# A change to a kernel

A Trainium2 kernel in raw Bass. Each change is traced through the code before it is run; then its result is given, and at the end why.

## The inputs

From the reference program:

~~~python
D_MODEL = 1024
BATCH = 1
SEQ = 256
DEPTH = 2
GRID_W = 64
N_BRANCH = 4
BRANCH_W = 256
HEAD_DIM = 64
ATT_HEADS = 4
ATT_KV_HEADS = 2
ATT_BLOCK = 128
ROPE_THETA = 10000.0
QK_EPS = 1e-6
RW_HEADS = 4
RW_DECAY_LORA = 64
RW_A_LORA = 64
RW_G_LORA = 128
RW_GN_EPS = 64e-5
RW_SIZES = (BRANCH_W, BRANCH_W, BRANCH_W, RW_DECAY_LORA, RW_DECAY_LORA, RW_A_LORA, RW_G_LORA)
RW_COLS = sum(RW_SIZES)
S5_GROUP = 16
S5_GROUPS = BRANCH_W // S5_GROUP
S5_STATE = 64
ML_HEADS = 4
ML_CHUNK = 64
ML_CONV_W = 5
IN_SIZES = (ATT_HEADS * HEAD_DIM, ATT_KV_HEADS * HEAD_DIM, ATT_KV_HEADS * HEAD_DIM, RW_COLS, BRANCH_W,
            2 * BRANCH_W, BRANCH_W, 2 * ML_HEADS, 2 * ML_HEADS, BRANCH_W)
IN_COLS = sum(IN_SIZES)
D_FF = 2816
N_EXPERTS = 8
TOP_K = 2
D_FF_EXPERT = 3584
N_DENSE = (DEPTH + 1) // 2
N_MOE = DEPTH // 2
ALPHA = (2 * DEPTH) ** 0.25
BETA = (8 * DEPTH) ** -0.25
LN_EPS = 1e-5
kernel_name = 'hybrid_gated_parallel_encoder'
~~~

The reference program's inputs, by name, type and shape:

~~~text
x: float32 [1, 256, 1024]
w_in: float32 [2, 1024, 2896]
b_in: float32 [2, 2896]
att_gq: float32 [2, 64]
att_gk: float32 [2, 64]
rw_mix: float32 [2, 2, 1088]
rw_w0: float32 [2, 2, 256]
rw_w2: float32 [2, 2, 64, 256]
rw_a0: float32 [2, 256]
rw_a2: float32 [2, 64, 256]
rw_g2: float32 [2, 128, 256]
rw_kk: float32 [2, 256]
rw_ka: float32 [2, 256]
rw_rk: float32 [2, 4, 64]
rw_ln_g: float32 [2, 256]
rw_ln_b: float32 [2, 256]
s5_lam_re: float32 [2, 2, 16, 64]
s5_lam_im: float32 [2, 2, 16, 64]
s5_log_dt: float32 [2, 2, 16]
s5_b_re: float32 [2, 16, 64, 16]
s5_b_im: float32 [2, 16, 64, 16]
s5_c_re: float32 [2, 2, 16, 16, 64]
s5_c_im: float32 [2, 2, 16, 16, 64]
s5_d: float32 [2, 256]
s5_glu_w: float32 [2, 256, 256]
s5_glu_b: float32 [2, 256]
ml_conv_w: float32 [2, 5, 512]
ml_conv_b: float32 [2, 512]
ml_ib: float32 [2, 2, 4]
ml_fb: float32 [2, 2, 4]
w_gate: float32 [2, 4, 1024, 1024]
b_gate: float32 [2, 4, 1024]
w_branch: float32 [2, 4, 256, 1024]
w_out: float32 [2, 1024, 1024]
ln1_g: float32 [2, 1024]
ln1_b: float32 [2, 1024]
ffn_w1: float32 [1, 1024, 2816]
ffn_w3: float32 [1, 1024, 2816]
ffn_w2: float32 [1, 2816, 1024]
moe_router: float32 [1, 1024, 8]
moe_w1: float32 [1, 8, 1024, 3584]
moe_w3: float32 [1, 8, 1024, 3584]
moe_w2: float32 [1, 8, 3584, 1024]
ln2_g: float32 [2, 1024]
ln2_b: float32 [2, 1024]
~~~

## The kernel

This version passes the check below. Parts that the changes do not touch are left out, as marked.

~~~python
from contextlib import ExitStack
import numpy as np
import concourse.bass as bass
from concourse import mybir
from concourse.alu_op_type import AluOpType as ALU
F32 = mybir.dt.float32
I32 = mybir.dt.int32
U32 = mybir.dt.uint32
ACT = mybir.ActivationFunctionType
AX = mybir.AxisListType.X
P = 128
T = 256
TT = T // P
D = 1024
KT = D // P
DEPTH = 2
W = 256
NBR = 4
HD = 64
# ... lines 20 to 22 left out
NE = 8
# ... lines 24 to 26 left out
CAP = 88
# ... lines 28 to 45 left out
STRIP = 64
# ... lines 47 to 124 left out
def encoder(nc, A):
    with ExitStack() as ctx:
        def sb(name, shape, dt=F32):
            return ctx.enter_context(nc.sbuf_tensor(name, shape, dt))
        def sem(name):
            return ctx.enter_context(nc.semaphore(name))
        banks = [ctx.enter_context(nc.psum_tensor(f"bank{i}", [P, 512], F32)) for i in range(8)]
        RB = 6
        ring = sb("ring", [P, RING, UNIT])
        x_tok = sb("x_tok", [P, TT, D])
        xT = sb("xT", [P, KT, T])
# ... lines 136 to 143 left out
        ln_cols = sb("ln_cols", [P, 2 * DEPTH, 2, KT])
# ... lines 145 to 158 left out
        def C(name, k=0, n=None):
            at, m = CO[name]
            return cst[:, at + k:at + (m if n is None else k + n)]
# ... lines 162 to 164 left out
        def M(name, k=0, n=None):
            at, m = PM[name]
            return pm[:, at + k:at + (m if n is None else k + n)]
        ident = C("ident")
        EPS6, EPSG, EPSL, HALFPI = (C("eps", k, 1) for k in range(4))
        S = {n: sem(n) for n in (
            "bank_filled", "act_freed", "dve_freed", "act_step", "dve_step", "x_lo_loaded", "x_hi_loaded", "w0_loaded", "early_loaded", "cst_loaded", "pv_loaded", "pm_loaded", "pv2_loaded", "pm2_loaded",
            "lnp_loaded", "ln_cols_loaded", "xT_ready", "xT_ready_dve", "p_ready", "pads_zeroed", "unit_used", "stored",
            "at_qg", "at_sq", "at_rs", "at_qr", "at_v", "at_max", "at_exp", "at_p", "at_pT", "at_done",
            "rw_params", "rw_scaled", "rw_shift", "rw_th", "rw_tg", "rw_sg", "rw_ta", "rw_tw", "rw_gate", "rw_kk",
            "rw_sq", "rw_ss", "rw_bonus", "rw_V", "rw_cum", "rw_exp", "rw_feat", "rw_tok", "rw_M", "rw_CT", "rw_P",
# ... lines 176 to 194 left out
            def step(ins, name=None, hold=True):
                name = name or own
                inc(ins, name)
                if hold:
                    eng.wait_ge(S[name], issued[name])
# ... lines 200 to 276 left out
        ml_vt = area(16160, TT, 4, HD + 1)
        ml_S = area(13088, 2, 2, T)
        ml_E, ml_W = area(14112, 2, 2, T), area(15136, 2, 2, T)
        ml_h, ml_so, ml_dn = area(17184, TT, W), area(3328, 2, T), area(17696, 8)
        mg_t, mg_t0 = area(18816, 512), area(3840, 512)
        merged = x_tok.rearrange("p a d -> p (a d)").rearrange("p (k t) -> p k t", k=KT)
# ... lines 283 to 299 left out
        ln_bs, ln_mv, ln_rstd = area(11264, TT, 2, 6), area(11288, TT, 2), area(11292, TT)
        ff_sl, ff_h = area(11300, 2, T), area(11812, 4, T)
        xg, xg_next = area(12836, KT, CAP), area(13604, KT, CAP)
        ys_part, x_cols = area(14372, 2 * P), area(14628, TT, 2 * P)
        ys = area(12836, D)
        sel, selw, selwT = area(15396, TT, CAP), area(18640, TT, P), area(15780, T)
        ro = area(16036, 40, 16)
        logitsT = area(16800, T)
        CAPP = 96
        yT = area(17100, 2, KT, CAPP)
        z_sum = xT.rearrange("p k t -> p (k t)").rearrange("p (a d) -> p a d", a=TT)
        nine = [area(16676 + 20 * k, TT, NE + 2) for k in range(3)]
        rank9, choice9, weight9 = (a[:, :, 0:NE + 1] for a in nine)
        def resid(doubled):
            return C("resid", P * doubled, P)
        def wait_xT(eng, call, tt, kt):
            if kt % 4 == 0 and not tt:
                eng.wait_ge(S["xT_ready"], 4 * (call - 1) + kt // 4 + 1)
            elif kt % 2 == 0 and tt:
                name, value = ("xT_ready", 4 * (call - 1) + 3) if kt < 4 else ("xT_ready_dve", 2 * (call - 1) + 1)
                eng.wait_ge(S[name], value + kt % 4 // 2)
        FILL_GATES = {0: (0, 3), 1: (1, 0), 2: (1, 1), 3: (1, 2), 4: (1, 3)}
        ROWS_LEVEL, TOKENS_LEVEL = 3, (1, 2)
        S5_BU_AT, S5_READ_AT, S5_ANGLE_AT = 1, {6: 0, 8: 1, 10: 2}, {1: 0, 3: 1, 5: 2, 7: 3}
# ... lines 324 to 329 stand in the diff
        ex_slot, ex_loaded = [], []
        for m in range(EX_RING):
            if m < len(extra):
                ex_slot.append(extra[m])
# ... lines 334 to 339 left out
        def _(pe):
            releases = {}
            def open_bank(name, release, count=None, bank=None):
                n = len(jobs)
                releases[release] = count or releases.get(release, 0) + 1
                if bank is None:
# ... lines 346 to 348 left out
                job_at[name] = n % RB if bank is None else bank
                unfilled.append(name)
                return banks[job_at[name]]
# ... lines 352 to 361 left out
            def transposed_x(call, ready, beside):
                for tt in range(TT):
                    for hf in range(2):
                        ready(tt, hf)
                        if tt and hf:
                            b = open_bank(("xT", call, tt, hf), "xT_ready_dve", 2 * call)
                        else:
                            b = open_bank(("xT", call, tt, hf), "xT_ready", 4 * (call - 1) + (4 if tt else hf + 1))
                        for k in range(4):
                            last = nc.tensor.transpose(b[:, k * P:(k + 1) * P],
                                                       x_tok[:, tt, (4 * hf + k) * P:(4 * hf + k + 1) * P], ident)
                        fill(last, ("xT", call, tt, hf))
                    if tt == 0:
                        beside(0, range(0, 4))
                beside(0, range(4, KT))
                beside(1, range(KT))
            def project_first(tt, kts):
                w = unit_wait(pe, ("in", 1, 0))
                if tt == 0 and kts[0] == 0:
                    open_bank(("in", 1, 0), "p_ready", bank=6)
                for kt in kts:
                    wait_xT(pe, 2, tt, kt)
                    for j in range(2):
                        last = mm(banks[6][:, j * T + tt * P:j * T + (tt + 1) * P], w[:, j, kt * P:(kt + 1) * P],
                                  xT[:, kt, tt * P:(tt + 1) * P], start=(tt == kt == j == 0), stop=(kt == KT - 1),
                                  skip_group_check=True)
# ... lines 388 to 390 left out
            def hidden_first(tt, kts):
                u0 = first_ff[0]
                for i in range(2):
                    if tt == 0 and kts[0] == 0:
                        pe.wait_ge(slot_loaded[i], 16 * slot_uses(u0 + i))
                    for g in range(2):
                        for kt in kts:
                            if i == g == 0:
                                wait_xT(pe, 1, tt, kt)
                            last = mm(banks[6 + i][:, g * T + tt * P:g * T + (tt + 1) * P],
                                      ring[:, i, (g * KT + kt) * P:(g * KT + kt + 1) * P],
                                      xT[:, kt, tt * P:(tt + 1) * P], start=(tt == kt == g == 0), stop=(kt == KT - 1),
                                      skip_group_check=True)
                    if tt:
                        last.then_inc(S["h_filled"], 1)
            def route_first(tt, kts):
                if tt == 0 and kts[0] == 0:
# ... lines 408 to 421 stand in the diff
                for k, (j0, n) in list(enumerate(IN_UNITS))[L:]:
                    if j:
                        w = unit_wait(pe, ("in", L, k))
                    else:
                        pe.wait_ge(S["w0_loaded"], 16)
                        w = stream[units["in", L, k]][2]
                    for i in range(n):
# ... lines 429 to 432 left out
                        for kt in range(KT):
                            if j == 0 and kt % 4 == 0:
                                pe.wait_ge(S[("x_lo_loaded", "x_hi_loaded")[kt // 4]], 16)
                            last = mm(b[:, (j % 2) * T:(j % 2 + 1) * T], w[:, i, kt * P:(kt + 1) * P], xT[:, kt, :],
                                      start=(kt == 0), stop=(kt == KT - 1))
# ... lines 438 to 449 left out
            def head_means(L):
                pe.wait_ge(S["at_sq"], L + 1)
                b = open_bank(("ms", L, 0), "act_freed")
                fill(mm(b[:, :], C("mean64"), at_sq[:, 0:2, :].rearrange("p a b -> p (a b)"), start=True, stop=True))
                b = open_bank(("ms", L, 1), "act_freed")
                fill(mm(b[:, 0:T], C("mean64"), at_sq[:, 2, :], start=True, stop=True))
            def rotations(L):
                pe.wait_ge(S["at_qg"], L + 1)
                b = open_bank(("rot", L, 0), "dve_freed")
                fill(mm(b[:, :], C("rot"), at_qg[:, 0:2, :].rearrange("p a b -> p (a b)"), start=True, stop=True))
                b = open_bank(("rot", L, 1), "dve_freed")
                fill(mm(b[:, 0:T], C("rot"), at_qg[:, 2, :], start=True, stop=True))
                b = open_bank(("v", L), "at_v")
                for tt in range(TT):
# ... lines 464 to 639 left out
            def s5_read(L, n):
                d, half = n // 2, n % 2
# ... lines 642 to 644 left out
                for k in range(4):
                    for i in range(4):
                        col = (0, 1, 2, 2)[k]
                        last = mm(banks[6 + half][32 * i:32 * i + 32, 0:T],
                                  s5_cc[:, col, (d * S5T + half * 4 + i) * 32:(d * S5T + half * 4 + i + 1) * 32],
                                  s5_pr[k][:, i, :], start=(d == 0 and k == 0), stop=(d == 1 and k == 3),
                                  skip_group_check=True)
# ... lines 652 to 745 left out
            def out_projection(L):
# ... lines 747 to 751 left out
                for u in range(4):
# ... lines 753 to 756 left out
                    for c, k in order:
                        kt = 2 * u + c
                        last = mm(b[k][:, :], merged[:, kt, (k // 2) * P:(k // 2 + 1) * P],
                                  w[:, c, (k % 2) * 512:(k % 2 + 1) * 512], start=False, stop=(kt == KT - 1),
                                  skip_group_check=True)
                        if kt == KT - 1:
# ... lines 763 to 769 left out
            def h_products(w, bank):
                for g in range(2):
                    for kt in range(KT):
                        last = mm(bank[:, g * T:(g + 1) * T], w[:, (g * KT + kt) * P:(g * KT + kt + 1) * P],
                                  xT[:, kt, :], start=(kt == 0), stop=(kt == KT - 1))
                last.then_inc(S["h_filled"], 1)
            def dense():
# ... lines 777 to 780 left out
                def hidden(s, i):
                    pe.wait_ge(slot_loaded[i], 16 * (u0 // RING + 1) + (s - i) * 4)
                    pe.wait_ge(S["h_ready"], s - 1)
                    h_products(ring[:, i, :], banks[6 + i % 2])
                def down(s, i, last_step=False):
                    pe.wait_ge(S["h_ready"], s + 1)
                    for k in range(4):
                        last = mm(banks[2 + k][:, :], ff_h[:, i, (k // 2) * P:(k // 2 + 1) * P],
                                  ring[:, i, 2 * D + (k % 2) * 512:2 * D + (k % 2 + 1) * 512],
                                  start=False, stop=last_step, skip_group_check=True)
# ... lines 791 to 794 left out
                for k in range(4):
                    residual(banks[2 + k], k // 2, k % 2, False)
                down(0, 0)
                with pe.Fori(0, FF_STEPS - 2, 4) as s:
                    for i in range(4):
                        hidden(s + i + 2, (i + 2) % 4)
                        down(s + i + 1, (i + 1) % 4)
                down(FF_STEPS - 1, (FF_STEPS - 1) % 4, True)
                issued["unit_used"] += FF_STEPS
# ... lines 804 to 811 stand in the diff
                mm(b[:, NE:2 * NE], C("ones"), ro[:, 0, 0:NE], start=True, stop=False)
# ... lines 813 to 830 stand in the diff
                    return last
                def turn(bank, at, src):
                    for c in range(0, P, STRIP):
                        last = mm(bank[c:c + STRIP, at:at + P], src[:, c:c + STRIP], ident, start=True, stop=True)
                    return last
                def block(it, at, n):
                    loads = pe.snap(at * 16)
                    steps = pe.snap(at * EX_RING)
                    def hidden(s):
# ... lines 840 to 842 left out
                        strips(ex_slot[s], xg, banks[HIDDEN_BANK[s]], n)
                    def down(s):
                        pe.wait_ge(S["h_ready"], steps + (h0 + s + 1))
                        for dt in range(KT):
                            for c in range(0, P, STRIP):
                                o = 2 * D + dt * P + c
                                last = mm(banks[2 + dt // 4][c:c + STRIP, dt % 4 * CAP:dt % 4 * CAP + n],
                                          ex_slot[s][:, o:o + STRIP], ACTIVE_H[:, s, 0:n],
                                          start=(s == 0 and dt % 4 == 0), stop=(s == EX_RING - 1),
                                          skip_group_check=True)
# ... lines 853 to 856 left out
                    pe.wait_ge(S["y_part"], at + 1)
# ... lines 858 to 864 left out
                    pe.wait_ge(S["sel_ready"], it + 2)
                    pe.wait_ge(S["xs_staged"], at + 1)
                    for i in range(2):
                        last = gather(banks[7], i * CAP, lambda tt, c: x_cols[:, tt, i * P + c:i * P + c + STRIP])
# ... lines 869 to 871 left out
                    for tt in range(TT):
                        for c in range(0, P, STRIP):
                            last = mm(banks[5][c:c + STRIP, tt * 2 * P:(tt + 1) * 2 * P],
                                      selwT[0:CAP, tt * P + c:tt * P + c + STRIP], ys_part[0:CAP, :], start=True,
# ... lines 876 to 878 left out
                def turn_selw(n):
                    pe.wait_ge(S["sel_ready"], n)
                    for tt in range(TT):
                        last = turn(banks[6], tt * P, selw[:, tt, :])
# ... lines 883 to 887 left out
                            turn_selw(it + 1)
                            with pe.Fori(0, BLOCKS) as b:
                                block(it, pe.snap(it * BLOCKS + b), PLACES[first])
                turn_selw(passes * NE + 1)
# ... lines 892 to 904 stand in the diff
                                  ys[0:CAP, hf * 512:(hf + 1) * 512], start=False, stop=True, skip_group_check=True)
                    last.then_inc(S["sc_filled"], 1)
            def gather(bank, at, cols):
                for tt in range(TT):
                    for c in range(0, P, STRIP):
                        last = mm(bank[c:c + STRIP, at:at + CAP], cols(tt, c), sel[:, tt, :], start=(tt == 0),
                                  stop=(tt == 1), skip_group_check=True)
                return last
            def strips(w, rhs, bank, n):
                for g in range(2):
                    for kt in range(KT):
                        for c in range(0, P, STRIP):
                            at = (g * KT + kt) * P + c
                            last = mm(bank[c:c + STRIP, g * CAP:g * CAP + n], w[:, at:at + STRIP], rhs[:, kt, 0:n],
                                      start=(kt == 0), stop=(kt == KT - 1), skip_group_check=True)
                last.then_inc(S["h_filled"], 1)
            for L in range(DEPTH):
# ... lines 922 to 930 left out
                transposed_x(2 * L + 1, lambda tt, hf: pe.wait_ge(S["ln_z"], 4 * L + 2 * tt + hf + 1),
                             (hidden_first, route_first)[L])
                if L == 0:
                    dense()
                    assert len(jobs) % RB == 0
                    transposed_x(2, lambda tt, hf: pe.wait_ge(S["ln_z2"], 2 * tt + hf + 1), project_first)
                else:
                    router()
                    experts()
        def bank_of(eng, key):
            eng.wait_ge(S["bank_filled"], filled_at[key])
            return banks[job_at[key]]
        def two(b):
            return b[:, :].rearrange("p (a b) -> p a b", a=2)
        def flat(a):
            return a.rearrange("p a b -> p (a b)")
        @block.scalar
# ... lines 948 to 957 stand in the diff
                        if k == 3 or (tt and k == 1):
                            step(ins, "xT_ready", hold=False)
            def gate(L, br, k):
                b = bank_of(act, ("gate", L, br, k))
# ... lines 962 to 964 left out
                for q in range(2):
                    ins = f(gate_chunk(br, k)[:, q * T:(q + 1) * T], two(b)[:, q, :], ACT.Tanh, scale=0.5,
                            bias=small[:, 64 + 8 * br + 2 * k + q:65 + 8 * br + 2 * k + q])
                step(ins, "mg_gate", hold=False)
            def project(L):
                act.wait_ge(S["pads_zeroed"], L + 1)
                s5_phases(L, 0)
                for k in range((NTILE + 1) // 2):
                    b = bank_of(act, ("in", L, k))
                    for q in range(2):
                        j = 2 * k + q
                        if j < NTILE:
                            ins = f(proj[:, j, 2:2 + T], two(b)[:, q, :], ACT.Identity, bias=V("b_in", j))
# ... lines 978 to 989 left out
            def attention(L):
                act.wait_ge(S["at_qr"], L + 1)
                act.wait_ge(S["rw_params"], L + 1)
                for j in range(9):
                    ins = f(rw_sh[:, j, :], proj[:, R0 + j, 2:2 + T], ACT.Identity, scale=small[:, 32 + j:33 + j])
                step(ins, "rw_scaled")
                for n in range(4):
                    b = bank_of(act, ("score", L, n))
                    act.wait_ge(S["at_max"], 4 * L + n + 1)
                    for tt in range(TT):
                        ins = f(at_p[:, n, tt, :], two(b)[:, tt, :], ACT.Exp, bias=small[:, 4 * n + tt:4 * n + tt + 1],
                                scale=HD ** -0.5, accum_out=small[:, 4 * n + 2 + tt:4 * n + 3 + tt])
# ... lines 1002 to 1040 left out
            def rwkv(L):
# ... lines 1042 to 1051 left out
                for d in range(2):
                    b = bank_of(act, ("rww", L, d))
                    for q in range(2):
                        ins = f(rw_cex[:, 2 * d + q, :], two(b)[:, q, :], ACT.Tanh, scale=0.5,
                                bias=small[:, 50 + 2 * d + q:51 + 2 * d + q])
# ... lines 1057 to 1106 left out
            def s5_angles(L, n):
# ... lines 1108 to 1112 left out
                step(f(flat(s5_sin[n % 2]), flat(s5_fr), ACT.Sin, scale=6.2831850), "s5_sin")
            def s5_end(L):
# ... lines 1115 to 1117 left out
                step(f(flat(at_rs[:, 0:2, :]), b[:, :], ACT.Ln, bias=EPS6), "act_freed")
                b = bank_of(act, ("ms", L, 1))
                step(f(at_rs[:, 2, :], b[:, 0:T], ACT.Ln, bias=EPS6), "act_freed")
                step(f(flat(at_rs), flat(at_rs), ACT.Exp, scale=-0.5), "at_rs")
# ... lines 1122 to 1124 left out
                step(f(flat(s5_g), flat(s5_g), ACT.Tanh, scale=0.7978845608028654), "s5_th")
                gate(L, 2, 1)
                b = bank_of(act, ("glu", L))
                for k in range(2):
                    ins = f(s5_u[:, k, :], two(b)[:, k, :], ACT.Tanh, scale=0.25, bias=small[:, 56 + k:57 + k])
                step(ins, "s5_glu")
            def mlstm(L):
# ... lines 1132 to 1134 left out
                for tt in range(TT):
# ... lines 1136 to 1139 left out
                step(f(flat(rw_q), b[:, :], ACT.Ln, bias=EPSG), "act_freed")
                step(f(flat(rw_q), flat(rw_q), ACT.Exp, scale=-0.5), "rw_rs")
                def scaled(h):
# ... lines 1143 to 1145 left out
                    step(f(ml_S[:, h % 2, :, :], two(b), ACT.Copy, scale=1.0 / 32), "ml_S", hold=False)
# ... lines 1147 to 1157 left out
                    gate(L, 3, h + 1)
                    weights(h + 2)
                gate(L, 3, 3)
            def norm(k, scale):
# ... lines 1162 to 1173 stand in the diff
                    act.wait_ge(S["h_ready"], before + (s - 1))
                f(ff_sl[:, i % 2, 0:n], bank[:, 0:n], ACT.Silu).then_inc(S["h_silu"], 1)
            def dense():
                for s in range(2):
                    gate_hidden(s, s, T, banks[6 + s], first=True)
                for s in range(2, FF_STEPS):
                    gate_hidden(s, s, T, banks[6 + s % 2])
                    if s == S5_TABLES_AT[0]:
                        act.wait_ge(S["pv2_loaded"], 16)
                        s5_tables(1, 0)
# ... lines 1184 to 1189 stand in the diff
                        .then_inc(S["z_init"], 1)
                act.wait_ge(S["passes_ready"], 1)
                passes = act.value_load(n_pass[0:1, 0:1], min_val=1, max_val=4)
                h0 = FF_STEPS
                with act.Fori(0, passes) as ps:
                    for e in range(NE):
# ... lines 1196 to 1198 left out
                        for s in range(EX_STEPS):
                            b = s // EX_RING
                            if s % EX_RING == 0:
                                if b or e:
                                    act.wait_ge(S["xg_gathered"], at + b)
                                nc.scalar.copy(x_cols, x_tok[:, :, 2 * P * b:2 * P * (b + 1)])\
                                    .then_inc(S["xs_staged"], 1)
                            gate_hidden(h0 + s, s, PLACES[e], banks[HIDDEN_BANK[s % EX_RING]], before=steps)
                    act.wait_ge(S["xg_gathered"], ps * (NE * BLOCKS) + NE * BLOCKS)
                act.wait_ge(S["yT_turned"], 1)
                nc.scalar.copy(ys[0:CAP, 0:512], banks[0][0:CAP, :]).then_inc(S["ys_lo"], 1)
# ... lines 1210 to 1217 left out
            for L in range(DEPTH):
# ... lines 1219 to 1229 left out
                else:
                    act.wait_ge(S["ro_diff"], 1)
                    step(f(ro[:, 4, 0:2], ro[:, 4, 0:2], ACT.Exp), "ro_exp")
# ... lines 1233 to 1235 left out
        def _(dve):
            step = stepper(dve, "dve_step")
            tt_, ts, stt, cp = (nc.vector.tensor_tensor, nc.vector.tensor_scalar, nc.vector.scalar_tensor_tensor,
# ... lines 1239 to 1516 left out
            def s5(L):
                q = lambda k: s5_q[:, k, :]
                s5_fraction(L, 0)
                for n in range(4):
                    cos, sin = s5_cos[n % 2], s5_sin[n % 2]
                    d, half = n // 2, n % 2
# ... lines 1523 to 1620 left out
            def read_xT(call):
                b = bank_of(dve, ("xT", call, 1, 1))
                for k in range(4):
                    kt = 4 + k
                    ins = ts(xT[:, kt, P:2 * P], b[:, k * P:(k + 1) * P], ln_cols[:, call - 1, 0, kt:kt + 1],
                             ln_cols[:, call - 1, 1, kt:kt + 1], ALU.mult, ALU.add)
                    if k % 2:
                        step(ins, "xT_ready_dve", hold=False)
# ... lines 1629 to 1644 left out
            def norm(k, sums, scale, name=None):
                for tt in range(TT):
# ... lines 1647 to 1649 left out
                    if k == 3:
                        dve.wait_ge(S["lnp_loaded"], 16)
                        for hf in range(2):
                            o = slice(hf * 512, (hf + 1) * 512)
                            step(stt(x_tok[:, tt, o], sums(tt, hf), ln_mv[:, tt, 0:1], ln_gb[:, 0, o], ALU.subtract,
                                     ALU.mult), hold=hf == 1)
                    dve.wait_ge(S["ln_sd"], TT * k + tt + 1)
                    step(nc.vector.reciprocal(ln_rstd[:, tt:tt + 1], ln_rstd[:, tt:tt + 1]))
                    for hf in range(2):
                        o = slice(hf * 512, (hf + 1) * 512)
                        if k == 3:
                            step(stt(x_tok[:, tt, o], x_tok[:, tt, o], ln_rstd[:, tt:tt + 1], ln_gb[:, 1, o], ALU.mult,
                                     ALU.add), "ln_done", hold=False)
                        else:
                            step(ts(x_tok[:, tt, o], sums(tt, hf), ln_mv[:, tt, 0:1], ln_rstd[:, tt:tt + 1], ALU.subtract,
                                    ALU.mult), name, hold=False)
            def gate_hidden(s, i, n, bank, before=None):
# ... lines 1667 to 1669 left out
                tt_(ff_h[:, i, 0:n], ff_sl[:, i % 2, 0:n], bank[:, n:2 * n], ALU.mult).then_inc(S["h_ready"], 1)
            def dense():
                for s in range(4):
                    gate_hidden(s, s, T, banks[6 + s % 2])
                for s in range(4, FF_STEPS):
                    gate_hidden(s, s % 4, T, banks[6 + s % 2], used_before["dense"])
# ... lines 1676 to 1683 left out
            def router():
                R = lambda k: ro[:, k, :]
                w2_ = lambda a: a.rearrange("p (t e) -> p t e", t=2)
                b = bank_of(dve, ("logits",))
                step(cp(R(1), b[:, 0:16]), "dve_freed")
                for tt in range(TT):
# ... lines 1690 to 1692 left out
                step(cp(R(3), ro_idx[:, :, :].rearrange("p a b -> p (a b)")))
                m, ix = w2_(R(2)), w2_(R(3))
                e8 = bc(C("e8"), 1, 2)
                tt_(w2_(R(6)), e8, bc(ix[:, :, 0], 2, NE), ALU.is_equal)
                step(tt_(w2_(R(7)), e8, bc(ix[:, :, 1], 2, NE), ALU.is_equal))
                step(tt_(R(0), R(6), R(7), ALU.add), "ro_done")
                step(tt_(R(4)[:, 0:2], m[:, :, 1], m[:, :, 0], ALU.subtract), "ro_diff")
                cp(choice9[:, :, 0:1], w2_(R(0))[:, :, 0:1])
                dve.wait_ge(S["ro_exp"], 1)
# ... lines 1702 to 1710 stand in the diff
                tt_(w2_(R(8)), w2_(R(6)), bc(R(5)[:, 0:2], 2, NE), ALU.mult)
                step(tt_(w2_(R(9)), w2_(R(7)), bc(R(5)[:, 2:4], 2, NE), ALU.mult))
                step(tt_(R(8), R(8), R(9), ALU.add))
            grid = lambda k: flat(ro[:, k:k + 4, :]).rearrange("p (a e) -> p a e", a=NE)
            counts, key, place = ro[:, 11, 0:NE], ro[:, 28, 0:NE], ro[:, 28, NE:2 * NE]
            at_place, scratch = grid(12), grid(16)
            in_place = ro[:, 29, 0:NE]
            def order_experts():
                step(stt(key, counts, float(NE), C("tie"), ALU.mult, ALU.add))
                step(tt_(scratch, bc(key, 1, NE), bc(key, 2, NE), ALU.is_gt))
                step(nc.vector.tensor_reduce(place, scratch, AX, ALU.add))
                step(tt_(at_place, bc(C("turn"), 2, NE), bc(place, 1, NE), ALU.is_equal))
                step(tt_(scratch, at_place, bc(counts, 1, NE), ALU.mult))
                step(nc.vector.tensor_reduce(in_place, scratch, AX, ALU.add))
            def count_passes():
                over = flat(ro[:, 20:22, :])[:, 0:3 * NE]
                step(tt_(over.rearrange("p (k e) -> p k e", k=3), bc(in_place, 1, 3),
                         C("places").rearrange("p (k e) -> p k e", k=3), ALU.is_gt))
                step(nc.vector.tensor_reduce(ro[:, 30, 0:NE], over.rearrange("p (k e) -> p e k", k=3), AX, ALU.add))
                step(nc.vector.tensor_reduce(ro[:, 31, 0:1], ro[:, 30, 0:NE], AX, ALU.max))
                step(ts(n_pass[:, :], ro[:, 31, 0:1], 1.0, None, ALU.add), "passes_ready", hold=False)
            def order_columns():
                w2_ = lambda a: a.rearrange("p (t e) -> p t e", t=2)
                big = flat(ro[:, 20:28, :]).rearrange("p (t a e) -> p t a e", t=2, a=NE)
                step(tt_(scratch, at_place, bc(C("e8"), 1, NE), ALU.mult))
                step(nc.vector.tensor_reduce(ro[:, 32, 0:NE], scratch, AX, ALU.add))
                step(cp(ex_id[:, :], ro[:, 32, 0:NE]), "ids_ready", hold=False)
                for dst, src in ((rank9, ro[:, 10, :]), (choice9, ro[:, 0, :]), (weight9, ro[:, 8, :])):
                    step(tt_(big, bc(at_place, 1, 2), bc(w2_(src), 2, NE), ALU.mult))
                    step(nc.vector.tensor_reduce(dst[:, :, 0:NE], big, AX, ALU.add))
                later = flat(ro[:, 20:23, :]).rearrange("p (t e k) -> p t e k", t=2, e=NE)
                step(tt_(later, bc(rank9[:, :, 0:NE], 3, 3),
                         bc(C("places").rearrange("p (k e) -> p e k", k=3), 1, 2), ALU.is_ge))
                step(nc.vector.tensor_reduce(w2_(ro[:, 33, :]), later, AX, ALU.add))
                step(tt_(w2_(ro[:, 33, :]), w2_(ro[:, 33, :]), bc(C("skip"), 1, 2), ALU.mult))
                step(tt_(rank9[:, :, 0:NE], rank9[:, :, 0:NE], w2_(ro[:, 33, :]), ALU.add))
                for dst in (choice9, weight9):
                    cp(dst[:, :, NE:NE + 1], dst[:, :, 0:1])
                step(ts(rank9[:, :, NE:NE + 1], rank9[:, :, 0:1], PASS, None, ALU.subtract))
            def experts():
                h0 = FF_STEPS
                def choose(e):
                    for tt in range(TT):
# ... lines 1754 to 1764 stand in the diff
                              ALU.add)
                def expert(it, e):
                    steps = dve.snap(it * EX_STEPS)
                    at = dve.snap(it * BLOCKS)
                    y = yT[:, e % 2, :, :]
                    for s in range(EX_STEPS):
                        b, i = s // EX_RING, s % EX_RING
                        bank = banks[HIDDEN_BANK[i]]
                        dve.wait_ge(S["h_silu"], steps + (h0 + s + 1))
                        if s == 1:
                            dve.wait_ge(S["selw_turned"], it + 1)
                            cp(selwT[0:CAP, :], banks[6][0:CAP, 0:T]).then_inc(S["wT_ready"], 1)
                        if s == 2:
                            choose(e + 1)
                        dve.wait_ge(S["unit_used"], steps + (used_before["experts"] + s - EX_RING + 1))
                        tt_(ACTIVE_H[:, i, 0:PLACES[e]], ff_sl[:, s % 2, 0:PLACES[e]],
                            bank[:, CAP:CAP + PLACES[e]], ALU.mult)\
                            .then_inc(S["h_ready"], 1)
                        if i < 4:
                            if s == 0:
                                dve.wait_ge(S["y_part"], at + 1)
                            for j in range(CAPP // 32):
                                ins = nc.vector.transpose(
                                    ys_part[32 * j:32 * j + 32, :].rearrange("p (n d) -> p n d", n=2)[:, :, 32 * i:32 * i + 32],
                                    yT[32 * i:32 * i + 32, 1 - e % 2, 2 * b:2 * b + 2, 32 * j:32 * j + 32])
# ... lines 1790 to 1794 left out
                        for k in range(2):
                            normed(xg_next, 2 * b + k, banks[7][:, k * CAP:(k + 1) * CAP]).then_inc(S["xg_ready"], 1)
                        if b == BLOCKS - 1:
                            dve.wait_ge(S["xg_ready"], KT * it + 2 * KT)
                            cp(flat(xg), flat(xg_next)).then_inc(S["xg_moved"], 1)
# ... lines 1800 to 1802 left out
                        tt_(z, banks[5][:, :].rearrange("p (a d) -> p a d", a=TT), z, ALU.add).then_inc(S["z_added"], 1)
                        dve.wait_ge(S["unit_used"], steps + (used_before["experts"] + s + 1))
                        if b:
                            dve.wait_ge(S["y_part"], at + b + 1)
                        for hf in range(2):
                            src = banks[2 + hf][:, 0:4 * CAP].rearrange("p (a c) -> p a c", a=4)[:, :, 0:PLACES[e]]
# ... lines 1809 to 1830 stand in the diff
                    for e in range(NE):
                        expert(dve.snap(ps * NE + e), e)
                    ts(rank9, rank9, PASS, None, ALU.subtract).then_inc(S["rank_moved"], 1)
                    dve.wait_ge(S["rank_moved"], ps + 1)
                dve.wait_ge(S["selw_turned"], passes * NE + 1)
                cp(selwT[0:CAP, :], banks[6][0:CAP, 0:T]).then_inc(S["wT_ready"], 1)
                dve.wait_ge(S["yT_turned"], 2)
                cp(ys[0:CAP, 512:D], banks[1][0:CAP, :]).then_inc(S["ys_hi"], 1)
# ... lines 1839 to 1845 left out
            for L in range(DEPTH):
# ... lines 1847 to 1851 left out
                norm(2 * L, lambda tt, hf: bank_of(dve, ("out", L, 2 * tt + hf))[:, :], 0.5, "ln_z")
                if L == 0:
                    dve.wait_ge(S["ln_cols_loaded"], 16)
                read_xT(2 * L + 1)
                if L == 0:
# ... lines 1857 to 1859 left out
                    read_xT(2)
                else:
                    router()
# ... lines 1863 to 1865 left out
        def _(sp):
# ... lines 1867 to 1873 left out
            sp.dma_start(xT[:, 0:4, :], A["xT"][:, 0:4, :]).then_inc(S["x_lo_loaded"], 16)
            sp.dma_start(first[:, 0, :], A["w_in"][0, 0]).then_inc(S["w0_loaded"], 16)
            sp.dma_start(xT[:, 4:KT, :], A["xT"][:, 4:KT, :]).then_inc(S["x_hi_loaded"], 16)
# ... lines 1877 to 1921 left out
            for n in range(2 * TT):
                tt, o = n // 2, slice((n % 2) * 512, (n % 2 + 1) * 512)
                sp.wait_ge(S["ln_done"], n + 1)
                sp.dma_start(A["out"][tt * P:(tt + 1) * P, o], x_tok[:, tt, o]).then_inc(S["stored"], 16)
            sp.wait_ge(S["stored"], 16 * 2 * TT)
        @block.gpsimd
        def _(pool):
            nc.gpsimd.memset(proj[:, :, 0:2], 0.0)
            nc.gpsimd.memset(proj[:, :, 2 + T:PITCH], 0.0).then_inc(S["pads_zeroed"], 1)
            pool.dma_start(ln_cols[:, :, :, :], A["ln_cols"]).then_inc(S["ln_cols_loaded"], 16)
# ... lines 1932 to 1961 left out
    flat = cols.reshape(-1)
# ... lines 1963 to 2055 left out
~~~

## The check

Each version is built for the chip and then run in the instruction-level simulator with its race detector on. The run must end, and the outputs must be finite and agree with the reference within bounds. A version can fail by a data race, a semaphore race, a deadlock, NaN or inf, wrong values, a read of memory that it has not written, or a refusal by the build. The simulator fills memory that was never written with NaN and refuses most reads of bytes that still belong to an earlier tile.

## Change 1, to the kernel above

~~~diff
--- before.py
+++ after.py
@@ -324,6 +324,7 @@
         S5_TABLES_AT, S5_WEIGHTS_AT = (4, 7, 12), 16
         BRANCH_DONE = [("at_done", 4), ("rw_done", 1), ("s5_done", 1), ("ml_done", 1)]
         FINAL_BANK = (4, 5, 7, 3)
+        FIRST_GATHERS = ((0, (0, 1, 2, 3)), (1, (4, 5)), (7, (6, 7)))
         BLOCKS = EX_STEPS // EX_RING
         HIDDEN_BANK, HIDDEN_LAST = (0, 1, 0, 1, 0, 1, 4), (3, 3, 2, 2, 2, 2, 7)
         ACTIVE_H = ff_h.rearrange("p a b -> p (a b)")[:, 0:EX_RING * CAP].rearrange("p (a b) -> p a b", a=EX_RING)
@@ -408,14 +409,19 @@
                     open_bank(("logits",), "dve_freed", bank=6)
                 for kt in kts:
                     wait_xT(pe, 3, tt, kt)
-                    last = mm(banks[6][:, tt * NE:(tt + 1) * NE], xT[:, kt, tt * P:(tt + 1) * P], M("router", kt * NE, NE),
-                              start=(tt == kt == 0), stop=(kt == KT - 1), skip_group_check=True)
+                    for c in range(0, P, STRIP):
+                        o = tt * P + c
+                        last = mm(banks[6][c:c + STRIP, tt * NE:(tt + 1) * NE], xT[:, kt, o:o + STRIP],
+                                  M("router", kt * NE, NE), start=(tt == kt == 0), stop=(kt == KT - 1),
+                                  skip_group_check=True)
                 if tt:
                     fill(last, ("logits",))
             def residual(bank, tt, hf, doubled):
                 for q in range(4):
-                    last = mm(bank[:, q * P:(q + 1) * P], xT[:, 4 * hf + q, tt * P:(tt + 1) * P], resid(doubled),
-                              start=(q == 0), stop=False, skip_group_check=True)
+                    for c in range(0, P, STRIP):
+                        o = tt * P + c
+                        last = mm(bank[c:c + STRIP, q * P:(q + 1) * P], xT[:, 4 * hf + q, o:o + STRIP], resid(doubled),
+                                  start=(q == 0), stop=False, skip_group_check=True)
                 return last
             def project(L):
                 j = 2 * L
@@ -804,8 +810,7 @@
             def router():
                 assert len(jobs) % RB == 0
                 all_banks_free()
-                for k in range(4):
-                    residual(banks[2 + k], k // 2, k % 2, False).then_inc(S["z_filled"], 1)
+                z_start(range(0, 2))
                 pe.wait_ge(S["ro_done"], 1)
                 b = open_bank(("rank",), "dve_freed", bank=7)
                 mm(b[:, 0:NE], C("before"), ro[:, 0, 0:NE], start=True, stop=True)
@@ -813,18 +818,21 @@
                 mm(b[:, NE:2 * NE], C("before"), ro[:, 0, NE:2 * NE], start=False, stop=True)
                 mm(b[:, 2 * NE:3 * NE], C("ones"), ro[:, 0, 0:NE], start=True, stop=False)
                 fill(mm(b[:, 2 * NE:3 * NE], C("ones"), ro[:, 0, NE:2 * NE], start=False, stop=True), ("rank",))
+                z_start(range(2, 3))
+            def z_start(parts):
+                for k in parts:
+                    residual(banks[2 + k], k // 2, k % 2, False).then_inc(S["z_filled"], 1)
             def experts():
                 h0 = FF_STEPS
                 used_before["experts"] = issued["unit_used"]
                 pe.wait_ge(S["sel_ready"], 1)
-                for g in range(2):
-                    for k in range(4):
-                        kt = 4 * g + k
-                        last = gather(banks[g], k * CAP, lambda tt, c: x_tok[:, tt, kt * P + c:kt * P + c + STRIP])
+                for bank, kts in FIRST_GATHERS:
+                    for k, kt in enumerate(kts):
+                        last = gather(banks[bank], k * CAP, lambda tt, c: x_tok[:, tt, kt * P + c:kt * P + c + STRIP])
                     last.then_inc(S["xg_filled"], 1)
+                z_start(range(3, 4))
                 pe.wait_ge(S["passes_ready"], 1)
                 passes = pe.value_load(n_pass[0:1, 0:1], min_val=1, max_val=4)
-                pe.wait_ge(S["z_init"], 4)
                 def turn_y(bank, at, src, dts):
                     for n, dt in enumerate(dts):
                         last = nc.tensor.transpose(bank[0:CAP, at + n * P:at + (n + 1) * P], src[:, dt, 0:CAP], ident)
@@ -892,13 +900,16 @@
                 pe.wait_ge(S["z_added"], passes * (NE * BLOCKS) + 1)
                 total = lambda k: mm(banks[FINAL_BANK[k]][:, :], ident, z_sum[:, k // 2, (k % 2) * 512:(k % 2 + 1) * 512],
                                      start=True, stop=False, skip_group_check=True)
+                total(0)
                 pe.wait_ge(S["y_part"], passes * (NE * BLOCKS) + 1)
                 turn_y(banks[0], 0, yT[:, 1, :, :], range(0, 4)).then_inc(S["yT_turned"], 1)
                 turn_y(banks[1], 0, yT[:, 1, :, :], range(4, 8)).then_inc(S["yT_turned"], 1)
-                for k in range(4):
-                    total(k)
+                total(1)
                 pe.wait_ge(S["wT_ready"], passes * NE + 1)
                 for tt in range(TT):
+                    if tt:
+                        total(2)
+                        total(3)
                     for hf in range(2):
                         pe.wait_ge(S[("ys_lo", "ys_hi")[hf]], 1)
                         last = mm(banks[FINAL_BANK[2 * tt + hf]][:, :], selwT[0:CAP, tt * P:(tt + 1) * P],
@@ -948,10 +959,10 @@
         def _(act):
             step = stepper(act, "act_step")
             f = nc.scalar.activation
-            def read_xT(call, half):
-                for tt, hf in (((0, 0), (0, 1)), ((1, 0),))[half]:
+            def read_xT(call, parts):
+                for tt, hf, ks in parts:
                     b = bank_of(act, ("xT", call, tt, hf))
-                    for k in range(4):
+                    for k in ks:
                         kt = 4 * hf + k
                         ins = f(xT[:, kt, tt * P:(tt + 1) * P], b[:, k * P:(k + 1) * P], ACT.Identity,
                                 scale=ln_cols[:, call - 1, 0, kt:kt + 1], bias=ln_cols[:, call - 1, 1, kt:kt + 1])
@@ -1162,12 +1173,12 @@
                 f(small[:, 60:61], C("ones", 0, 1), ACT.Sqrt)
                 for tt in range(TT):
                     if tt and k < 3:
-                        read_xT(k + 1, 0)
+                        read_xT(k + 1, ((0, 0, (0, 1)),))
                     act.wait_ge(S["ln_sum"], TT * k + tt + 1)
                     step(f(ln_rstd[:, tt:tt + 1], ln_mv[:, tt, 1:2], ACT.Sqrt,
                            bias=C("eps", 5, 1) if scale == 0.5 else EPSL), "ln_sd", hold=False)
                 if k < 3:
-                    read_xT(k + 1, 1)
+                    read_xT(k + 1, ((0, 0, (2, 3)), (0, 1, range(4)), (1, 0, range(4))))
             def gate_hidden(s, i, n, bank, first=False, before=0):
                 act.wait_ge(S["h_filled"], before + (s + 1))
                 if not first:
@@ -1184,6 +1195,11 @@
                     if s == S5_TABLES_AT[1]:
                         s5_tables(1, 1)
             def experts():
+                act.wait_ge(S["xg_filled"], 3)
+                bank, kts = FIRST_GATHERS[2]
+                for k, kt in enumerate(kts):
+                    f(xg[:, kt, :], banks[bank][:, k * CAP:(k + 1) * CAP], ACT.Identity, scale=ln_cols[:, 2, 0, kt:kt + 1],
+                      bias=ln_cols[:, 2, 1, kt:kt + 1]).then_inc(S["xg_ready"], 1)
                 act.wait_ge(S["z_filled"], 4)
                 for k in range(4):
                     nc.scalar.copy(z_sum[:, k // 2, (k % 2) * 512:(k % 2 + 1) * 512], banks[2 + k][:, :])\
@@ -1702,9 +1718,15 @@
                 step(ts(R(5)[:, 0:2], R(4)[:, 0:2], 1.0, None, ALU.add))
                 step(nc.vector.reciprocal(R(5)[:, 0:2], R(5)[:, 0:2]))
                 step(tt_(R(5)[:, 2:4], R(4)[:, 0:2], R(5)[:, 0:2], ALU.mult))
+                nc.vector.memset(selw[:, :, :], 0.0)
                 b = bank_of(dve, ("rank",))
                 cp(rank9[:, :, 0:1], w2_(b[:, 0:16])[:, :, 0:1])
                 step(cp(flat(ro[:, 10:12, :])[:, 0:24], b[:, 0:24]), "dve_freed")
+                choose_first()
+            def choose_first():
+                for tt in range(TT):
+                    ins = ts(sel[:, tt, :], C("cap"), rank9[:, tt, 0:1], choice9[:, tt, 0:1], ALU.is_equal, ALU.mult)
+                ins.then_inc(S["sel_ready"], 1)
             def route_weights():
                 R = lambda k: ro[:, k, :]
                 w2_ = lambda a: a.rearrange("p (t e) -> p t e", t=2)
@@ -1754,11 +1776,8 @@
                         if e < NE + 1:
                             ts(sel[:, tt, :], C("cap"), rank9[:, tt, e:e + 1], choice9[:, tt, e:e + 1], ALU.is_equal,
                                ALU.mult)
-                        if e:
-                            ins = ts(selw[:, tt, 0:CAP], C("cap"), rank9[:, tt, e - 1:e], weight9[:, tt, e - 1:e],
-                                     ALU.is_equal, ALU.mult)
-                        else:
-                            ins = nc.vector.memset(selw[:, tt, :], 0.0)
+                        ins = ts(selw[:, tt, 0:CAP], C("cap"), rank9[:, tt, e - 1:e], weight9[:, tt, e - 1:e],
+                                 ALU.is_equal, ALU.mult)
                     ins.then_inc(S["sel_ready"], 1)
                 def normed(dst, kt, src):
                     return ts(dst[:, kt, :], src, ln_cols[:, 2, 0, kt:kt + 1], ln_cols[:, 2, 1, kt:kt + 1], ALU.mult,
@@ -1809,22 +1828,20 @@
                             dst = y[:, 4 * hf:4 * hf + 4, 0:PLACES[e]]
                             ins = tt_(dst, src, dst, ALU.add) if b else cp(dst, src)
                         ins.then_inc(S["y_part"], 1)
-                choose(0)
                 order_experts()
                 count_passes()
-                dve.wait_ge(S["sel_ready"], 1)
                 nc.vector.memset(yT[:, 0, :, CAP:CAPP], 0.0)
-                nc.vector.memset(flat(yT[:, 1, :, :]), 0.0).then_inc(S["y_part"], 1)
-                for g in range(2):
-                    dve.wait_ge(S["xg_filled"], g + 1)
-                    for k in range(4):
-                        ins = normed(xg, 4 * g + k, banks[g][:, k * CAP:(k + 1) * CAP])
-                        ins.then_inc(S["xg_ready"], 1)
+                nc.vector.memset(flat(yT[:, 1, :, :]), 0.0)
+                for n, (bank, kts) in enumerate(FIRST_GATHERS[0:2]):
+                    dve.wait_ge(S["xg_filled"], n + 1)
+                    for k, kt in enumerate(kts):
+                        normed(xg, kt, banks[bank][:, k * CAP:(k + 1) * CAP]).then_inc(S["xg_ready"], 1)
                 dve.wait_ge(S["xg_ready"], KT)
                 nc.vector.memset(ro[:, 39, 0:1], 0.0).then_inc(S["xg_moved"], 1)
                 route_weights()
                 order_columns()
                 dve.wait_ge(S["z_init"], 4)
+                nc.vector.memset(ro[:, 37, 0:1], 0.0).then_inc(S["y_part"], 1)
                 nc.vector.memset(ro[:, 38, 0:1], 0.0).then_inc(S["z_added"], 1)
                 passes = dve.value_load(n_pass[0:1, 0:1], min_val=1, max_val=4)
                 with dve.Fori(0, passes) as ps:
~~~

### Trace

1. The hunks in order.
 - A new constant `FIRST_GATHERS` maps bank 0 to kt 0-3, bank 1 to kt 4-5 and bank 7 to kt 6-7.
 - `route_first` and `residual` cut each matmul into two 64-partition strips (bank 6; the banks passed to `residual`).
 - `router` fills banks 2 and 3, then rank (bank 7), then bank 4, through a new `z_start`.
 - PE `experts` gathers into banks 0, 1 and 7 (three `xg_filled`), then fills bank 5, and drops its wait on `z_init`.
 - The tail spreads `total(0..3)` over banks 4, 5, 7, 3.
 - ACT `read_xT` takes explicit parts, and `norm` splits them 2 + 10 tiles.
 - ACT `experts` normalises kt 6-7 from bank 7 and increments `xg_ready`.
 - DVE: `selw` memset and first `sel` move into the router, `choose` loses e = 0, and the first `y_part` moves to a memset of `ro[:, 37, 0:1]`.

2. Strips: does a second `start` wipe partial sums? In `route_first`, tt=0, kt=0 issues c=0 (partitions 0-63, quadrants 0-1) and c=64 (quadrants 2-3), both with start. The Trainium skill's PSUM page says a start clears bits over the bank times the quadrants written, so the strips clear disjoint bits. For kt=1 both accumulate. At tt=1, columns 8-15 have clear bits, so kt=0 overwrites and kt 1-7 add. In `residual`, q=0 starts on both halves; q=1..3 overwrite fresh columns. Shapes: lhsT [128, 64], out [64, 8] or [64, 128]. Only the last matmul carries the increment, and the skill says PE matmuls complete in program order.

3. `read_xT` counts. The first call `((0, 0, (0, 1)),)` runs k=0,1 with tt=0, so `k == 3 or (tt and k == 1)` never fires. The second call gives (0,0) k=3 → 1, (0,1) k=3 → 2, (1,0) k=1 → 3, k=3 → 4. The total is 4 per call, and the meanings match `wait_xT` (+1, +2, +3, +4) and the bank releases `hf + 1` and 4. `bank_of` for (0,0) is asked twice with the same value, which is harmless.
 Does the delay close a cycle? ACT now waits `ln_sum` for tt=1 before finishing tt=0. DVE produces that sum from its accumulated banks, filled before `transposed_x` begins. PE's `beside(0, ...)` blocks on `xT_ready` meanwhile, but DVE's `norm` needs only `ln_sd` from ACT, which is not behind PE's beside. ACT's early read needs bank (0,0), which needs only `ln_z` 1. No cycle.

4. Bank 7: can the new gather overwrite rank while DVE reads it? DVE runs `cp(rank9[:, :, 0:1], ...)`, then `step(cp(...), "dve_freed")` with hold, then `choose_first()`, whose last `ts` increments `sel_ready`. PE's gathers follow `pe.wait_ge(S["sel_ready"], 1)`. Both bank reads lie before that increment on a strict FIFO engine, the second one explicitly waited for. Closed.
 Operands of `choose_first`: rank9 column 0 is the first cp, choice9 column 0 was copied before the `ro_exp` wait; held steps follow both. These are the columns that `choose(0)` used, still before `order_columns` rewrites them.

5. Gather groups. For each k, tt=0 starts both strips and tt=1 closes them before the next k, so each start clears only finished groups. Banks 0 and 1 are free after `all_banks_free()`. Widths are 4*88=352 and 2*88=176 columns, inside 512.

6. `xg_ready` now has two incrementers: DVE gives 4 + 2 = 6, ACT gives 2. DVE waits for KT = 8, which only all eight meet. Then `xg_moved` is incremented. No printed wait asks for a partial count; the wait inside `hidden` is among left-out lines. The next round waits `KT * it + 2 * KT` = 16 with DVE's own 8 more, intact.
 ACT's operands: `xg[:, kt, :]` is [128, 88], the source is bank 7 columns k*88, and scale and bias are the `ln_cols[:, 2, ...]` columns DVE used. ScalarE may read PSUM.

7. `xg_filled` ends at 3 instead of 2 before the loop. Does a later wait count from 2? The printed loop waits use `xg_gathered`, which has no initial increment. DVE's wait before reading bank 7 is left out (1790 to 1794), so it stays a small open point; the name `xg_gathered` is what the printed ACT waits take for the block gather.
 Bank 7's reuse by the block gather: PE waits `S["xs_staged"], at + 1`, and ACT stages `x_cols` after its two bank-7 reads on its FIFO. That orders the reuse.

8. Removed `pe.wait_ge(S["z_init"], 4)`: what else keeps PE off banks 2-5 until ACT copies them? `down(0)` writes banks 2 and 3 after `h_ready >= steps + h0 + 1`. DVE gives that after `h_silu` h0+1 and, earlier, after `dve.wait_ge(S["z_init"], 4)`. Bank 4 is hidden index 6, whose place in the pipeline is left out. Bank 5 is written by the scatter beside waits on `y_part` at+1; y_part's first increment now also follows `z_init` 4, on DVE. PE's `pe.wait_ge(S["y_part"], at + 1)` precedes the scatter. Thus bank 5 is closed, and banks 2-3 too.
 Could hidden(6) reach bank 4 before any such wait? The hidden banks 0 and 1 alternate, so hidden(2) into bank 0 needs hidden(0) consumed, which already needs `h_ready` past h0. Index 6 comes after it on PE's queue.

9. z_sum shares xT. Part 3 of the residual reads xT after the gathers, and ACT writes z_sum only after `z_filled` 4, that is, after all four parts. No overlap. ACT now waits `xg_filled` 3 first: PE reaches it after `sel_ready`, which needs `ro_exp` from ACT, already issued. PE's `z_start(range(3, 4))` needs nothing from ACT, so `z_init` is reached.

10. DVE initialisation. `selw` is zeroed before the held rank step and `sel_ready`, so `turn_selw(1)` reads zeros. `choose(e + 1)` runs with e+1 = 1..8, so `e - 1:e` is never negative; the sel_ready count is still 1 plus one per expert. Columns 88-127 of selw stay zero. yT's memset without increment precedes the ro 37 memset on the same queue, with many held steps between. Row 37 lies in `area(16036, 40, 16)`, and no printed line uses it otherwise. The dropped DVE wait on sel_ready protected no DVE read before the next `choose`.

11. Tail. `total(0)` writes bank 4 after final `z_added`; DVE's last hidden multiply precedes that add in program order. `total(1)` writes bank 5, whose reader is that add. `total(2)` (bank 7) and `total(3)` (bank 3) come after `y_part`, which covers bank 3's last read. At tt=0 only banks 4 and 5 are accumulated, both started; at tt=1 banks 7 and 3 are started first. DVE's norm of tt=0 reads 4 and 5 while PE writes 7 and 3: different banks. z_sum is not written by that norm.

12. Weighing: every printed path closes. The riskiest access is PE's reuse of banks 2-5 without its own `z_init` wait, closed by `dve.wait_ge(S["z_init"], 4)` ahead of the moved `y_part` increment and by `h_ready`. Remaining doubt sits in the unprinted waits and in `hidden`. The forecast is a pass.

Verdict before the run: it passes the check (chance of passing: 88 in 100).

### Result

The version passed the check. It also gave the right result on a Trainium2 chip.

## Why change 1 passed

A near version failed with a data race:

~~~text
PsumBankConflict: PSUM bank conflict (core 0): Activation READ(bank1) and the earlier DVE READ(bank1) both use PSUM bank 1, partitions 0-31, and nothing orders them: the earlier instruction is DVE instruction #959 and engine Activation is only synchronized with DVE instructions through #940.
[cut]
~~~

From that version to this one:

~~~diff
--- before.py
+++ after.py
@@ -325,4 +325,5 @@
         BRANCH_DONE = [("at_done", 4), ("rw_done", 1), ("s5_done", 1), ("ml_done", 1)]
         FINAL_BANK = (4, 5, 7, 3)
+        FIRST_GATHERS = ((0, (0, 1, 2, 3)), (1, (4, 5)), (7, (6, 7)))
         BLOCKS = EX_STEPS // EX_RING
         HIDDEN_BANK, HIDDEN_LAST = (0, 1, 0, 1, 0, 1, 4), (3, 3, 2, 2, 2, 2, 7)
@@ -826,8 +827,7 @@
                 used_before["experts"] = issued["unit_used"]
                 pe.wait_ge(S["sel_ready"], 1)
-                for g in range(2):
-                    for k in range(4):
-                        kt = 4 * g + k
-                        last = gather(banks[g], k * CAP, lambda tt, c: x_tok[:, tt, kt * P + c:kt * P + c + STRIP])
+                for bank, kts in FIRST_GATHERS:
+                    for k, kt in enumerate(kts):
+                        last = gather(banks[bank], k * CAP, lambda tt, c: x_tok[:, tt, kt * P + c:kt * P + c + STRIP])
                     last.then_inc(S["xg_filled"], 1)
                 z_start(range(3, 4))
@@ -1196,8 +1196,9 @@
                         s5_tables(1, 1)
             def experts():
-                act.wait_ge(S["xg_filled"], 2)
-                for k in range(2, 4):
-                    f(xg[:, 4 + k, :], banks[1][:, k * CAP:(k + 1) * CAP], ACT.Identity,
-                      scale=ln_cols[:, 2, 0, 4 + k:5 + k], bias=ln_cols[:, 2, 1, 4 + k:5 + k]).then_inc(S["xg_ready"], 1)
+                act.wait_ge(S["xg_filled"], 3)
+                bank, kts = FIRST_GATHERS[2]
+                for k, kt in enumerate(kts):
+                    f(xg[:, kt, :], banks[bank][:, k * CAP:(k + 1) * CAP], ACT.Identity, scale=ln_cols[:, 2, 0, kt:kt + 1],
+                      bias=ln_cols[:, 2, 1, kt:kt + 1]).then_inc(S["xg_ready"], 1)
                 act.wait_ge(S["z_filled"], 4)
                 for k in range(4):
@@ -1720,7 +1721,7 @@
                 nc.vector.memset(selw[:, :, :], 0.0)
                 b = bank_of(dve, ("rank",))
-                step(cp(rank9[:, :, 0:1], w2_(b[:, 0:16])[:, :, 0:1]))
+                cp(rank9[:, :, 0:1], w2_(b[:, 0:16])[:, :, 0:1])
+                step(cp(flat(ro[:, 10:12, :])[:, 0:24], b[:, 0:24]), "dve_freed")
                 choose_first()
-                step(cp(flat(ro[:, 10:12, :])[:, 0:24], b[:, 0:24]), "dve_freed")
             def choose_first():
                 for tt in range(TT):
@@ -1832,9 +1833,8 @@
                 nc.vector.memset(yT[:, 0, :, CAP:CAPP], 0.0)
                 nc.vector.memset(flat(yT[:, 1, :, :]), 0.0)
-                for g in range(2):
-                    dve.wait_ge(S["xg_filled"], g + 1)
-                    for k in range(4 - 2 * g):
-                        ins = normed(xg, 4 * g + k, banks[g][:, k * CAP:(k + 1) * CAP])
-                        ins.then_inc(S["xg_ready"], 1)
+                for n, (bank, kts) in enumerate(FIRST_GATHERS[0:2]):
+                    dve.wait_ge(S["xg_filled"], n + 1)
+                    for k, kt in enumerate(kts):
+                        normed(xg, kt, banks[bank][:, k * CAP:(k + 1) * CAP]).then_inc(S["xg_ready"], 1)
                 dve.wait_ge(S["xg_ready"], KT)
                 nc.vector.memset(ro[:, 39, 0:1], 0.0).then_inc(S["xg_moved"], 1)
~~~

The easiest break was the work newly shared between DVE and ACT. Before the change DVE alone read both gather banks; now ACT normalises kt 6 and 7 while DVE handles kt 0 to 5, with no wait between the two. `FIRST_GATHERS` keeps them apart: DVE reads banks 0 and 1, ACT reads bank 7.

The near version left kt 6 and 7 in bank 1, so ACT's `act.wait_ge(S["xg_filled"], 2)` and DVE's second wait were met by the same PE increment. The message gives both as READ(bank1), partitions 0-31, with ACT synchronized with DVE only through #940 and the DVE read at #959. The pair is the two normalising loops: of the lines that differ, no others read bank 1, and with ACT's share moved to bank 7 the check passed. The deciding rule is in the message and in the Trainium skill's PSUM page: two engines on one bank and quadrant collide, reads against reads included and at disjoint columns.

Bank 7 also held the rank result. Both DVE copies of it now precede `choose_first()`, whose `sel_ready` PE awaits before gathering; ACT follows through `xg_filled` 3. In the near version the `"dve_freed")` copy came after `choose_first()`; no run of bank 7 gathers with that order is shown.

The trace in hindsight. Steps 4 and 6 come nearest to the deciding point: step 4 orders the rank reads before PE's bank 7 gather, and step 6 places ACT's source in bank 7. Neither asks whether ACT and DVE read one bank together, so the main risk was closed by the layout rather than by an argument; step 12 ranked the dropped `z_init` wait higher. Step 8 argues about bank 4 past left-out lines, and step 11's claim that the last multiply precedes the final add also rests on an unprinted condition. Step 7 leaves DVE's later bank 7 wait open. The pass, in simulator and on the chip, shows no failure at these points but does not print those lines.

To carry over. When PSUM evacuation is split between VectorE and ScalarE, check that no bank and quadrant is read by both without a wait between them, even for disjoint columns. If one share moves to another bank, check that the bank's earlier reader finishes before the increment that admits the new writer.
